# Layer-1 attention start-up moved into the last value-projection unit: early scores, row maxima, exponentials and first probability transpose across PE, ACT, DVE and Pool

A Trainium2 kernel in raw Bass, reviewed for correctness before it was run.

## The reference

~~~python
import math
import jax, jax.numpy as jnp
from jax import lax
import numpy as np
D_MODEL = 1024
BATCH = 1
SEQ = 256
DEPTH = 2
N_HEADS = 16
HEAD_DIM = D_MODEL // N_HEADS
ROPE_THETA = 10000.0
N_MIXERS = 2
DN_ALPHA = (2 * DEPTH) ** 0.25
DN_BETA = (8 * DEPTH) ** -0.25
LN_EPS = 1e-5
NEG = -1e30
FORCE = 1e9
NSA_KV_GROUPS = 4
NSA_HPG = N_HEADS // NSA_KV_GROUPS
NSA_KV_DIM = NSA_KV_GROUPS * HEAD_DIM
NSA_CMP_LEN = 32
NSA_CMP_STRIDE = 16
NSA_CMP_HIDDEN = 256
NSA_SEL_BLOCK = 64
NSA_SEL_TOPN = 16
NSA_WINDOW = 512
NSA_QB = 64
NSA_IN_DIM = D_MODEL + 6 * NSA_KV_DIM + 3 * N_HEADS
MOBA_BLOCK = 256
MOBA_TOPK = 3
MOBA_QB = 16
MOBA_IN_DIM = 3 * D_MODEL
N_EXPERTS = 16
N_GROUPS = 4
EXPERTS_PER_GROUP = N_EXPERTS // N_GROUPS
TOP_K = 2
D_EXPERT = 512
N_NSA_LAYERS = (DEPTH + 1) // 2
N_MOBA_LAYERS = DEPTH // 2
kernel_name = 'nsa_moba_interleaved_grouped_moe_deepnorm'
def layer_norm(x, g, b):
    xf = x.astype(jnp.float32)
    mu = xf.mean(-1, keepdims=True)
    var = jnp.mean(jnp.square(xf - mu), -1, keepdims=True)
    return ((xf - mu) * lax.rsqrt(var + LN_EPS) * g.astype(jnp.float32) + b.astype(jnp.float32)).astype(x.dtype)
def rope_tables(pos):
    inv = 1.0 / (ROPE_THETA ** (jnp.arange(0, HEAD_DIM, 2, dtype=jnp.float32) / HEAD_DIM))
    ang = pos.astype(jnp.float32)[:, None] * inv[None, :]
    return jnp.cos(ang), jnp.sin(ang)
def apply_rope(x, cos, sin):
    x1, x2 = jnp.split(x.astype(jnp.float32), 2, axis=-1)
    return jnp.concatenate([x1 * cos - x2 * sin, x2 * cos + x1 * sin], axis=-1).astype(x.dtype)
def _split_heads(t, n):
    B, S, _ = t.shape
    return t.reshape(B, S, n, HEAD_DIM).transpose(0, 2, 1, 3)
def _merge_chunks(o):
    nc, B, H, qb, dh = o.shape
    return o.transpose(1, 0, 3, 2, 4).reshape(B, nc * qb, H * dh)
def nsa_mixer(h, w_in, w_out, cmp_k_w1, cmp_k_w2, cmp_v_w1, cmp_v_w2, cmp_k_pos, cmp_v_pos):
    B, S, _ = h.shape
    G, HPG, dh = NSA_KV_GROUPS, NSA_HPG, HEAD_DIM
    L, STR, SB, W, QB = NSA_CMP_LEN, NSA_CMP_STRIDE, NSA_SEL_BLOCK, NSA_WINDOW, NSA_QB
    n_cmp = (S - L) // STR + 1
    n_sel = S // SB
    top_n = min(NSA_SEL_TOPN, n_sel)
    scale = dh ** -0.5
    proj = h @ w_in
    splits = np.cumsum([D_MODEL] + [NSA_KV_DIM] * 6).tolist()
    q, kc_raw, vc_raw, ks, vs, kw, vw, gates = jnp.split(proj, splits, axis=-1)
    cos, sin = rope_tables(jnp.arange(S))
    q = apply_rope(_split_heads(q, N_HEADS), cos, sin).reshape(B, G, HPG, S, dh)
    ks = apply_rope(_split_heads(ks, G), cos, sin)
    kw = apply_rope(_split_heads(kw, G), cos, sin)
    vs = _split_heads(vs, G)
    vw = _split_heads(vw, G)
    win_idx = jnp.arange(n_cmp)[:, None] * STR + jnp.arange(L)[None, :]
    cmp_end = win_idx[:, -1]
    def compress(t, pos_emb, w1, w2):
        blocks = _split_heads(t, G)[:, :, win_idx] + pos_emb
        return jax.nn.gelu(blocks.reshape(B, G, n_cmp, L * dh) @ w1) @ w2
    ccos, csin = rope_tables(cmp_end)
    kc = apply_rope(compress(kc_raw, cmp_k_pos, cmp_k_w1, cmp_k_w2), ccos, csin)
    vc = compress(vc_raw, cmp_v_pos, cmp_v_w1, cmp_v_w2)
    ci = jnp.arange(n_cmp)[:, None]
    sj = jnp.arange(n_sel)[None, :]
    overlap = ((ci * STR < (sj + 1) * SB) & (ci * STR + L > sj * SB)).astype(jnp.float32)
    ks_blk = ks.reshape(B, G, n_sel, SB, dh)
    vs_blk = vs.reshape(B, G, n_sel, SB, dh)
    pad = ((0, 0), (0, 0), (W, 0), (0, 0))
    kw_pad = jnp.pad(kw, pad)
    vw_pad = jnp.pad(vw, pad)
    bi = jnp.arange(B)[:, None, None, None]
    gi = jnp.arange(G)[None, :, None, None]
    blk_ids = jnp.arange(n_sel)
    def chunk(c):
        s0 = c * QB
        tq = s0 + jnp.arange(QB)
        qc = lax.dynamic_slice_in_dim(q, s0, QB, axis=3)
        sc = jnp.einsum('bghqd,bgnd->bghqn', qc, kc, preferred_element_type=jnp.float32) * scale
        cmask = cmp_end[None, :] <= tq[:, None]
        pc = jax.nn.softmax(jnp.where(cmask, sc, NEG), axis=-1) * cmask
        o_cmp = jnp.einsum('bghqn,bgnd->bghqd', pc.astype(vc.dtype), vc)
        imp = jnp.einsum('bghqn,nj->bgqj', pc, overlap)
        jq = s0 // SB
        forced = (blk_ids == 0) | (blk_ids == jq) | (blk_ids == jq - 1)
        imp = jnp.where(blk_ids > jq, NEG, jnp.where(forced, FORCE, imp))
        _, sel = lax.top_k(imp, top_n)
        kg = ks_blk[bi, gi, sel].reshape(B, G, QB, top_n * SB, dh)
        vg = vs_blk[bi, gi, sel].reshape(B, G, QB, top_n * SB, dh)
        kpos = (sel[..., None] * SB + jnp.arange(SB)).reshape(B, G, QB, top_n * SB)
        smask = (kpos <= tq[None, None, :, None])[:, :, None]
        ss = jnp.einsum('bghqd,bgqkd->bghqk', qc, kg, preferred_element_type=jnp.float32) * scale
        ps = jax.nn.softmax(jnp.where(smask, ss, NEG), axis=-1)
        o_slc = jnp.einsum('bghqk,bgqkd->bghqd', ps.astype(vg.dtype), vg)
        kwc = lax.dynamic_slice_in_dim(kw_pad, s0, W + QB, axis=2)
        vwc = lax.dynamic_slice_in_dim(vw_pad, s0, W + QB, axis=2)
        wpos = s0 - W + jnp.arange(W + QB)
        wmask = (wpos[None, :] <= tq[:, None]) & (wpos[None, :] > tq[:, None] - W) & (wpos[None, :] >= 0)
        sw = jnp.einsum('bghqd,bgkd->bghqk', qc, kwc, preferred_element_type=jnp.float32) * scale
        pw = jax.nn.softmax(jnp.where(wmask, sw, NEG), axis=-1)
        o_win = jnp.einsum('bghqk,bgkd->bghqd', pw.astype(vwc.dtype), vwc)
        return o_cmp, o_slc, o_win
    o_cmp, o_slc, o_win = lax.map(chunk, jnp.arange(S // QB))
    def heads(o):
        return _merge_chunks(o.reshape(-1, B, N_HEADS, QB, dh)).reshape(B, S, N_HEADS, dh)
    g = jax.nn.sigmoid(gates).reshape(B, S, 3, N_HEADS, 1)
    o = g[:, :, 0] * heads(o_cmp) + g[:, :, 1] * heads(o_slc) + g[:, :, 2] * heads(o_win)
    return o.reshape(B, S, D_MODEL) @ w_out
def moba_mixer(h, w_in, w_out):
    B, S, _ = h.shape
    BLK, QB, dh, H = MOBA_BLOCK, MOBA_QB, HEAD_DIM, N_HEADS
    nb = -(-S // BLK)
    s_pad = nb * BLK
    top_k = min(MOBA_TOPK, nb)
    n_g = top_k * BLK
    scale = dh ** -0.5
    q, k, v = jnp.split(h @ w_in, 3, axis=-1)
    cos, sin = rope_tables(jnp.arange(S))
    q = apply_rope(_split_heads(q, H), cos, sin)
    k = apply_rope(_split_heads(k, H), cos, sin)
    v = _split_heads(v, H)
    padw = ((0, 0), (0, 0), (0, s_pad - S), (0, 0))
    k_blk = jnp.pad(k, padw).reshape(B, H, nb, BLK, dh)
    v_blk = jnp.pad(v, padw).reshape(B, H, nb, BLK, dh)
    k_mean = k_blk.astype(jnp.float32).mean(axis=3)
    bi = jnp.arange(B)[:, None, None, None]
    hi = jnp.arange(H)[None, :, None, None]
    blk_ids = jnp.arange(nb)
    def chunk(c):
        s0 = c * QB
        tq = s0 + jnp.arange(QB)
        cb = s0 // BLK
        qc = lax.dynamic_slice_in_dim(q, s0, QB, axis=2)
        gsc = jnp.einsum('bhqd,bhnd->bhqn', qc.astype(jnp.float32), k_mean)
        gsc = jnp.where(blk_ids < cb, gsc, NEG)
        _, sel = lax.top_k(gsc, top_k)
        valid = jnp.repeat(sel < cb, BLK, axis=-1)
        kg = k_blk[bi, hi, sel].reshape(B, H, QB, n_g, dh)
        vg = v_blk[bi, hi, sel].reshape(B, H, QB, n_g, dh)
        ko = k_blk[:, :, cb]
        vo = v_blk[:, :, cb]
        omask = (cb * BLK + jnp.arange(BLK))[None, :] <= tq[:, None]
        sg = jnp.einsum('bhqd,bhqkd->bhqk', qc, kg, preferred_element_type=jnp.float32) * scale
        so = jnp.einsum('bhqd,bhkd->bhqk', qc, ko, preferred_element_type=jnp.float32) * scale
        s = jnp.concatenate([jnp.where(valid, sg, NEG), jnp.where(omask, so, NEG)], axis=-1)
        p = jax.nn.softmax(s, axis=-1).astype(v.dtype)
        return (jnp.einsum('bhqk,bhqkd->bhqd', p[..., :n_g], vg)
                + jnp.einsum('bhqk,bhkd->bhqd', p[..., n_g:], vo))
    o = lax.map(chunk, jnp.arange(S // QB))
    return _merge_chunks(o) @ w_out
def grouped_moe(h, router_w, router_bias, w_gate, w_up, w_down):
    B, S, D = h.shape
    xt = h.reshape(B * S, D)
    scores = jax.nn.sigmoid((xt @ router_w).astype(jnp.float32))
    biased = scores + router_bias.astype(jnp.float32)
    grp = biased.reshape(-1, N_GROUPS, EXPERTS_PER_GROUP)
    grp_score = lax.top_k(grp, 2)[0].sum(-1)
    _, g_sel = lax.top_k(grp_score, 1)
    emask = jnp.repeat(jnp.arange(N_GROUPS)[None, :] == g_sel, EXPERTS_PER_GROUP, axis=-1)
    _, e_sel = lax.top_k(jnp.where(emask, biased, NEG), TOP_K)
    w_sel = jnp.take_along_axis(scores, e_sel, axis=-1)
    w_sel = w_sel / w_sel.sum(-1, keepdims=True)
    gate = jnp.einsum('tk,tke->te', w_sel, jax.nn.one_hot(e_sel, N_EXPERTS, dtype=jnp.float32)).astype(xt.dtype)
    out = jnp.zeros_like(xt)
    for e in range(N_EXPERTS):
        he = jax.nn.silu(xt @ w_gate[e]) * (xt @ w_up[e])
        out = out + (he @ w_down[e]) * gate[:, e:e + 1]
    return out.reshape(B, S, D)
def setup_inputs(seed: int = 0) -> dict:
    key = jax.random.key(seed)
    ks = jax.random.split(key, 18)
    f32 = jnp.float32
    nrm = lambda k, shape, s: jax.random.normal(k, shape, f32) * s
    beta = DN_BETA
    KV = NSA_KV_DIM
    nsa_col = np.concatenate([np.ones(D_MODEL), np.ones(KV), np.full(KV, beta), np.ones(KV),
                              np.full(KV, beta), np.ones(KV), np.full(KV, beta),
                              np.ones(3 * N_HEADS)]).astype(np.float32)
    moba_col = np.concatenate([np.ones(2 * D_MODEL), np.full(D_MODEL, beta)]).astype(np.float32)
    cmp_in = NSA_CMP_LEN * HEAD_DIM
    return {
        'x': jax.random.normal(ks[0], (BATCH, SEQ, D_MODEL), f32),
        'nsa_w_in': nrm(ks[1], (N_NSA_LAYERS, D_MODEL, NSA_IN_DIM), D_MODEL ** -0.5) * jnp.asarray(nsa_col),
        'nsa_w_out': nrm(ks[2], (N_NSA_LAYERS, D_MODEL, D_MODEL), D_MODEL ** -0.5 * beta),
        'nsa_cmp_k_w1': nrm(ks[3], (N_NSA_LAYERS, cmp_in, NSA_CMP_HIDDEN), cmp_in ** -0.5),
        'nsa_cmp_k_w2': nrm(ks[4], (N_NSA_LAYERS, NSA_CMP_HIDDEN, HEAD_DIM), NSA_CMP_HIDDEN ** -0.5),
        'nsa_cmp_v_w1': nrm(ks[5], (N_NSA_LAYERS, cmp_in, NSA_CMP_HIDDEN), cmp_in ** -0.5),
        'nsa_cmp_v_w2': nrm(ks[6], (N_NSA_LAYERS, NSA_CMP_HIDDEN, HEAD_DIM), NSA_CMP_HIDDEN ** -0.5 * beta),
        'nsa_cmp_k_pos': nrm(ks[7], (N_NSA_LAYERS, NSA_CMP_LEN, HEAD_DIM), 0.1),
        'nsa_cmp_v_pos': nrm(ks[8], (N_NSA_LAYERS, NSA_CMP_LEN, HEAD_DIM), 0.1),
        'moba_w_in': nrm(ks[9], (N_MOBA_LAYERS, D_MODEL, MOBA_IN_DIM), D_MODEL ** -0.5) * jnp.asarray(moba_col),
        'moba_w_out': nrm(ks[10], (N_MOBA_LAYERS, D_MODEL, D_MODEL), D_MODEL ** -0.5 * beta),
        'router_w': nrm(ks[11], (D_MODEL, N_EXPERTS), D_MODEL ** -0.5),
        'router_bias': nrm(ks[12], (N_EXPERTS,), 0.01),
        'moe_w_gate': nrm(ks[13], (DEPTH, N_EXPERTS, D_MODEL, D_EXPERT), D_MODEL ** -0.5),
        'moe_w_up': nrm(ks[14], (DEPTH, N_EXPERTS, D_MODEL, D_EXPERT), D_MODEL ** -0.5),
        'moe_w_down': nrm(ks[15], (DEPTH, N_EXPERTS, D_EXPERT, D_MODEL), D_EXPERT ** -0.5 * beta),
        'ln_g': 1.0 + nrm(ks[16], (DEPTH, 2, D_MODEL), 0.05),
        'ln_b': nrm(ks[17], (DEPTH, 2, D_MODEL), 0.05),
    }
def reference(x, nsa_w_in, nsa_w_out, nsa_cmp_k_w1, nsa_cmp_k_w2, nsa_cmp_v_w1, nsa_cmp_v_w2,
              nsa_cmp_k_pos, nsa_cmp_v_pos, moba_w_in, moba_w_out, router_w, router_bias,
              moe_w_gate, moe_w_up, moe_w_down, ln_g, ln_b):
    for layer in range(DEPTH):
        j = layer // N_MIXERS
        if layer % N_MIXERS == 0:
            mix = nsa_mixer(x, nsa_w_in[j], nsa_w_out[j], nsa_cmp_k_w1[j], nsa_cmp_k_w2[j],
                            nsa_cmp_v_w1[j], nsa_cmp_v_w2[j], nsa_cmp_k_pos[j], nsa_cmp_v_pos[j])
        else:
            mix = moba_mixer(x, moba_w_in[j], moba_w_out[j])
        x = layer_norm(DN_ALPHA * x + mix, ln_g[layer, 0], ln_b[layer, 0])
        ffn = grouped_moe(x, router_w, router_bias, moe_w_gate[layer], moe_w_up[layer], moe_w_down[layer])
        x = layer_norm(DN_ALPHA * x + ffn, ln_g[layer, 1], ln_b[layer, 1])
    return x
_drawn_inputs = setup_inputs
def setup_inputs(seed=0):
    import zlib
    import numpy as np
    out = dict(_drawn_inputs(seed))
    spreads = {}
    factors = {'nsa_cmp_k_w1': 3.705, 'nsa_cmp_k_w2': 3.61, 'nsa_cmp_k_pos': 8.0, 'nsa_cmp_v_pos': 3.051}
    for name, (base, spread) in spreads.items():
        noise = np.random.default_rng([zlib.crc32(name.encode()), seed]).standard_normal(out[name].shape)
        drawn = base * np.exp(spread * noise) if base else spread * noise
        out[name] = __import__('jax').numpy.asarray(drawn.astype(out[name].dtype))
    for name, factor in factors.items():
        out[name] = (out[name] * factor).astype(out[name].dtype)
    return out
~~~

## The kernel before

This version passed the check below.

Parts that the change does not touch are left out, as marked.

~~~python
from collections import namedtuple
from contextlib import ExitStack
import numpy as np
import concourse.bass as bass
from concourse import mybir
F32 = mybir.dt.float32
F32R = mybir.dt.float32r
BF16 = mybir.dt.bfloat16
I32 = mybir.dt.int32
ALU = mybir.AluOpType
ACT = mybir.ActivationFunctionType
AX = mybir.AxisListType
P = 128
D, S = 1024, 256
T = S // P
KJ = D // P
H, DH = 16, 64
G, HPG = 4, 4
UNIT = 512
NEG = -1e30
ALPHA = 4.0 ** 0.25
EPS = 1e-5
CL, CS = 32, 16
NC = (S - CL) // CS + 1
CH = 256
E, EG = 16, 4
FE = 512
FJ = FE // P
PAIRS = E // 2
SLOTS = 64
ROUNDS = S // SLOTS
WBUF = 3
SLOT = 8
DUOS = PAIRS // 2
CONST = {}
# ... lines 36 to 41 left out
NCONST = _at
def constants():
# ... lines 44 to 67 left out
    put("ccos", np.tile(cos, (G, 1)))
    put("csin", np.tile(sin, (G, 1)))
# ... lines 70 to 77 left out
def build(nc, x, consts, w_in0, w_out0, cmp_kw1, cmp_kw2, cmp_vw1, cmp_vw2, cmp_kpos, cmp_vpos,
          w_in1, w_out1, router_w, router_b, w_gate, w_up, w_down, ln_g, ln_b, ln_cols, out):
    ctx = ExitStack()
    with ctx:
        def sb(name, shape, dt=F32):
            return ctx.enter_context(nc.sbuf_tensor(name, shape, dt))
        def sb_twice(name, shape):
            with nc.sbuf_tensor(name + "_r", shape, F32R) as rounded:
                pass
            return sb(name, shape), rounded
        def sem(name):
            return ctx.enter_context(nc.semaphore(name))
        slot_r = []
        for n in range(SLOT):
            with ExitStack() as room:
                if n:
                    room.enter_context(nc.sbuf_tensor(f"below_slot{n}", [P, n, KJ * UNIT], F32))
                slot_r.append(room.enter_context(nc.sbuf_tensor(f"slot{n}_r", [P, KJ * UNIT], F32R)))
# ... lines 96 to 99 left out
        X = sb("X", [P, T, D])
# ... lines 101 to 114 left out
        ps = ctx.enter_context(nc.psum_tensor("ps", [P, 8, 512], F32))
# ... lines 116 to 125 left out
        OT = [R6[:, 1536 + j * S:1536 + (j + 1) * S] for j in range(6)] + [R5[:, 2560 + j * S:2560 + (j + 1) * S] for j in range(2)]
        R6r = R56r[:, 3 * D:6 * D]
        OT_HI = [R6r[:, 1536 + j * S:1536 + (j + 1) * S] for j in range(6)]
        OT_LO = [R2r[:, j * S:(j + 1) * S] for j in range(6)]
# ... lines 130 to 132 left out
        WO_HI = [[flat[0][:, 0], flat[0][:, 1], flat[1][:, 0], flat[1][:, 1], wh[:, 0], flat[0][:, 2], flat[0][:, 3]],
                 [flat[1][:, 2], flat[1][:, 3], wh[:, 1], wh[:, 2], wl[:, 0], wl[:, 1], wl[:, 2]]]
        PIECED = 6
        WO_AT = [0] * 2 + [1] + [2, 1, 1] * 2 + [1] * 3
        WO = [(w, j) for w in range(2) for j in range(PIECED)]
        OT2 = [R6[:, 1536 + u * 512:2048 + u * 512] for u in range(3)] + [R5[:, 2560:3072]]
        parts = lambda v: [v[:, n * UNIT:(n + 1) * UNIT] for n in range(v.shape[1] // UNIT)]
        FIRST_HI = [parts(R3r[:, :]) + parts(R4r[:, 0:D]) + parts(R56r[:, 5 * D:6 * D]),
                    parts(R2r[:, :]) + parts(R56r[:, 2 * D:3 * D]) + parts(R56r[:, 5 * D:6 * D])]
        Y = R4[:, :].rearrange("p (a c) -> p a c", a=T)
# ... lines 143 to 147 left out
        PR = [R5[:, n * 1024:(n + 1) * 1024] for n in range(2)]
        PT = [R6[:, 0:1024].rearrange("p (a x) -> p a x", a=2),
# ... lines 150 to 171 left out
        Y_BANK, LOGITS = [4, 5, 6, 5], [4, 7]
        Pm = wh[:, 0].rearrange("p (a e c) -> p a e c", a=T, e=4)
        GP = R4[:, 3 * FE:4 * FE].rearrange("p (a e c) -> p a e c", a=T, e=4)
# ... lines 175 to 177 left out
        posT = tiny(2 * 16).rearrange("p (w m) -> p w m", w=2)
        sums = tiny(24).rearrange("p (m a s) -> p m a s", m=3, a=2)
        nmax = tiny(16).rearrange("p (m a s) -> p m a s", m=2, a=2)
        coef = tiny(24).rearrange("p (m a s) -> p m a s", m=3, a=2)
        bst = tiny(T * 12).rearrange("p (a h s) -> p a h s", a=T, h=2)
# ... lines 183 to 218 left out
        LS = namedtuple("LS", "xt xh xt_sb proj rope_mul roped copied tr tr_copied s_done mx exp coef scaled "
                              "pt pt_sb pv ot_sb mix ln_in")
        L = LS(*(sem(n) for n in LS._fields))
        base = [LS(*[0] * len(LS._fields)),
                LS(xt=4, xh=4, xt_sb=4, proj=11, rope_mul=8, roped=8, copied=7, tr=8, tr_copied=8, s_done=12, mx=12, exp=12,
                   coef=12, scaled=12, pt=12, pt_sb=12, pv=12, ot_sb=8, mix=4, ln_in=32)]
        gates_t, gates_t_sb = sem("gates_t"), sem("gates_t_sb")
        kcvc_t, stat_done, gelu, hg_t, hgt_sb, w2_done, kc_rope, kc_add, kct, kct_sb, v_blocks = (
            sem(n) for n in "kcvc_t stat_done gelu hg_t hgt_sb w2_done kc_rope kc_add kct kct_sb v_blocks".split())
        c_scored, c_less, c_exp, c_scaled, c_t, c_t_sb = (sem(f"cmp_{n}") for n in "scored less exp scaled t t_sb".split())
        LN = namedtuple("LN", "stats rstd x_ready")
        N = LN(*(sem(f"ln_{n}") for n in LN._fields))
        def ready(k, t, w):
            return 2 * (k * T + t) + w + 1
        RT = namedtuple("RT", "scaled stats y_sb grw xt xt_sb logits fixed score sel pos hot table over xp xl ln_in")
        R = RT(*(sem(f"route_{n}") for n in RT._fields))
        rbase = [RT(*[0] * len(RT._fields)), RT(scaled=1, stats=4, y_sb=4, grw=1, xt=4, xt_sb=4, logits=T, fixed=T, score=T, sel=T, pos=T, hot=1, table=1, over=1,
                                               xp=2 * T, xl=2 * T, ln_in=32)]
        RD = namedtuple("RD", "gate_part gate_done up_done gathered onehot gp silu h xe xa gt gsum ht ht_sb y0 y y_hi y_lo comb")
        main = RD(*(sem(f"{n}_main") for n in RD._fields))
        XD = namedtuple("XD", "w " + " ".join(f for f in RD._fields if f != "gate_part") + " shift")
        spare = [XD(*(sem(f"{n}_more{l}") for n in XD._fields)) for l in range(2)]
        NSA_COLS = [1024, 1536, 2048, 0, 512]
        ROPE0 = [2, 0]
        ROPED = [8, 8]
        LAST = [11, 12]
        U0 = [0, 7]
        OUT = [5, 6, 13, 14]
        STREAM = ([("unit", 0), ("unit", 1), ("unit", 2), ("cmp", 0), ("cmp", 1), ("unit", 3), ("unit", 4), ("unit", 5),
                   ("unit", 6)] + [("moe", n) for n in range(6 * PAIRS)] + [("unit", u) for u in range(7, 15)]
                  + [("moe", 6 * PAIRS + n) for n in range(6 * PAIRS)])
        AT = {what: c for c, what in enumerate(STREAM)}
        LASTROUND = 6 * PAIRS - 6
        EARLY = (SLOT + 1, SLOT + 2)
# ... lines 253 to 265 left out
        SLOT_OF, BEFORE = places_of_stream()
        in_halves = lambda what: what[0] != "moe" or what[1] % (6 * PAIRS) >= LASTROUND or what[1] % (6 * PAIRS) in EARLY
        in_quarters = lambda what: what[0] == "moe" and what[1] % (6 * PAIRS) in EARLY
        def in_slot(what):
            n = SLOT_OF[AT[what]]
            return ring[:, n] if n < SLOT else extra
        def landing(what, h):
            c = AT[what]
            n = sum(1 + in_quarters(STREAM[b]) for b in range(c + 1)
                    if SLOT_OF[b] == SLOT_OF[c] and (h == 0 or in_halves(STREAM[b])))
            return landed[SLOT_OF[c]][h], 16 * n
        def wait_consumed(eng, what):
# ... lines 278 to 283 left out
            elif n in OUT:
                l, w = divmod(OUT.index(n), 2)
                eng.wait_ge(L.mix, base[l].mix + T + w + 1)
            elif n in U0:
                l = U0.index(n)
                eng.wait_ge(L.proj, base[l].proj + T)
            else:
                eng.wait_ge(w_lo, chunk(n, KJ - 1) + 1)
        GATES = 4 * KJ
        chunk = lambda u, j: (u - 1) * KJ + j if u < 5 else GATES + 1 + (u - 8) * KJ + j
        def first_lo_at(l, j):
            return slot_r[SLOT_OF[AT[("unit", U0[l])]]][:, j * UNIT:(j + 1) * UNIT]
        def wait_buffer(eng, c):
            c -= WBUF
            if c < 0:
                return
            if c == GATES:
                eng.wait_ge(L.proj, 11)
                return
            l, v, j = (0, c // KJ, c % KJ) if c < GATES else (1, (c - GATES - 1) // KJ, (c - GATES - 1) % KJ)
            if j == KJ - 1:
                eng.wait_ge(L.proj, base[l].proj + 2 * (v + 2))
            else:
                eng.wait_ge(w_used, (4 * l + v) * (KJ - 1) + j + 1)
        def ropes(l, n):
            return max(0, min(n + 1 - ROPE0[l], ROPED[l]))
        def copies(l, n):
            return min(n + 1, 6) + (n >= 10) if l == 0 else max(0, n + 1 - 8)
        ITEMS = [12, 8]
        tile_of = lambda l, m: min(m % 3, 1) if l == 0 else m % T
        keys = lambda l, m: (tile_of(l, m) + 1) * P
        segs = lambda l, m: UNIT // keys(l, m) if l == 0 else 2
        def probs(l, m):
            n = 2 * segs(l, m) * keys(l, m)
            v = R6[:, 512:1024] if n == 512 else PR[m % 2] if l == 0 else PR[m // 2 % 2]
            return v.rearrange("p (a s k) -> p a s k", a=2, s=segs(l, m))
        def heads_of(l, m):
            if l:
                return range(m // T * 2, m // T * 2 + 2)
            g, r = divmod(m, 3)
            return range(2 * g, 2 * g + 2) if r == 0 else range(2 * g + r - 1, 2 * g + r)
        def probs_t(l, m):
            return R6[:, 0:512].rearrange("p (a x) -> p a x", a=2) if l and m % T == 0 else PT[m % 2]
        def score_bank(l, m):
            return 2 * (m % 2) if l == 0 or m != 1 else 6
        def wo_lo_at(w, j):
            return slot_r[SLOT_OF[AT[("unit", OUT[w])]]][:, j * UNIT:(j + 1) * UNIT]
        def wo_chunks(l, m):
            first = sum(WO_AT[:m])
            return list(enumerate(WO))[first:first + WO_AT[m]] if l == 0 else []
        block = ctx.enter_context(nc.Block())
        @block.sync
        def _(sp):
            def unit_src(u):
                if u < 5:
# ... lines 339 to 433 left out
            for l in range(2):
                B, C = base[l], rbase[l]
# ... lines 436 to 439 left out
                for n in range(ahead):
                    load_expert(6 * PAIRS * l + n)
                sp.wait_ge(L.pt, B.pt + ITEMS[l])
                load_ln(2 * l, L.ln_in)
                for n in range(ahead, SLOT + 1):
# ... lines 445 to 458 left out
            sp.dma_start(out[0:P, :], X[:, 0]).then_inc(out_done, 16)
            sp.wait_ge(L.scaled, base[1].scaled + ITEMS[1] + 1)
            sp.dma_start(out[P:S, UNIT:D], X[:, 1, UNIT:D]).then_inc(out_done, 16)
            sp.wait_ge(N.x_ready, ready(3, 1, 0))
# ... lines 463 to 469 left out
        V = [R4[:, 0:D].rearrange("p (a c) -> p a c", a=T), R4[:, :].rearrange("p (a c) -> p a c", a=T)]
        kT = R3[:, :].rearrange("p (j t) -> p j t", t=S)
        @block.tensor
        def _(pe):
            mm, tp = nc.tensor.matmul, nc.tensor.transpose
            def transpose_tile(a, signal, bank, wait):
                for w in range(2):
                    wait(w)
                    for jj in range(4):
                        j = 4 * w + jj
                        last = tp(ps[:, bank + w, jj * P:(jj + 1) * P], X[:, a, j * P:(j + 1) * P], ident)
                    last.then_inc(signal, 1)
            def keep_warm(bank, n):
                for _ in range(n):
                    mm(ps[:, bank, :], identb[:, :], bc(causalb[:, :], 1, 4), start=True, stop=True, skip_group_check=True)
            def project(l, i):
                B = base[l]
                n = 2 * i
                if n >= 4:
                    if ropes(l, n - 3):
                        pe.wait_ge(L.rope_mul, B.rope_mul + ropes(l, n - 3))
                    if copies(l, n - 3):
                        pe.wait_ge(L.copied, B.copied + copies(l, n - 3))
                for j in range(KJ):
                    c = chunk(U0[l] + i, j)
                    if l and i == 5 and j == KJ - 1:
                        scores(1, 0)
                        scores(1, 1)
                    pe.wait_ge(w_lo, c + 1)
                    for a in range(T):
                        to, tok = ps[:, (n + a) % 4, :], slice(a * P, (a + 1) * P)
                        mm(to, xh[:, j, tok], wh[:, c % WBUF], start=(j == 0), stop=False)
                        mm(to, xh[:, j, tok], wl[:, c % WBUF], start=False, stop=False)
                        last = mm(to, xl[:, j, tok], wh[:, c % WBUF], start=False, stop=(j == KJ - 1))
                        if j == KJ - 1:
                            last.then_inc(L.proj, 1)
                    if j < KJ - 1:
                        last.then_inc(w_used, 1)
            def project_first(l):
                B = base[l]
                for a in range(T):
                    for j in range(KJ):
                        if j % 4 == 0:
                            pe.wait_ge(L.xt_sb, B.xt_sb + 2 * a + j // 4 + 1)
                        if a == 0:
                            pe.wait_ge(first_lo, KJ * l + j + 1)
                        to, tok = ps[:, a, :], slice(a * P, (a + 1) * P)
                        mm(to, xh[:, j, tok], FIRST_HI[l][j], start=(j == 0), stop=False)
                        mm(to, xh[:, j, tok], first_lo_at(l, j), start=False, stop=False)
                        last = mm(to, xl[:, j, tok], FIRST_HI[l][j], start=False, stop=(j == KJ - 1))
                        if j == KJ - 1:
                            last.then_inc(L.proj, 1)
                        if a == 0 and j == (6, 4)[l]:
# ... lines 523 to 526 left out
            def transpose_roped(l, r):
                B = base[l]
# ... lines 529 to 538 left out
            def scores(l, m):
                B = base[l]
                t, n, many = tile_of(l, m), keys(l, m), segs(l, m)
                if m == 0:
                    pe.wait_ge(L.tr_copied, B.tr_copied + (5, 8)[l])
# ... lines 544 to 549 left out
                if m >= 2:
                    pe.wait_ge(L.exp, B.exp + m - 1)
                half_ = [slice(64 * a, 64 * a + 64) for a in range(2)]
                to = [ps[:, score_bank(l, m) + a, 0:many * n].rearrange("p (s k) -> p s k", s=many) for a in range(2)]
                for a in range(2):
                    mm(to[a][:, :, t * P:n], identb[:, :], bc(causalb[:, :], 1, many), start=True, stop=False, skip_group_check=True)
# ... lines 556 to 563 left out
            def transpose_probs(l, m):
                B = base[l]
                pe.wait_ge(L.scaled, B.scaled + m + 1)
                if m >= 1:
                    pe.wait_ge(L.pt_sb, B.pt_sb + m)
                p = probs(l, m)
                blocks = keys(l, m) // P
                for a in range(2):
                    for x in range(segs(l, m)):
                        for k in range(blocks):
                            at = (x * blocks + k) * P
                            last = tp(ps[:, 4 + a, at:at + P], p[:, a, x, k * P:(k + 1) * P], ident)
                last.then_inc(L.pt, 1)
            def times_v(l, m):
                B = base[l]
# ... lines 579 to 582 left out
                if m == 0 and l == 0:
                    pe.wait_ge(c_less, 1)
                pt = probs_t(l, m)
                half_ = [slice(64 * a, 64 * a + 64) for a in range(2)]
                if l == 0:
# ... lines 588 to 590 left out
                    for b in range(2):
                        for k in range(min(r, 1) + 1):
                            for a in range(2):
                                if r == 0:
                                    p, at = pt[:, a].rearrange("p (i b c) -> p i b c", i=2, b=2)[:, :, b], bank[half_[a], :, 0:P]
                                else:
                                    p, at = pt[:, a, (2 * b + k) * P:(2 * b + k + 1) * P], bank[half_[a], r - 1, P:S]
                                last = mm(at, value(k, b, a), p, start=(r == 0 and b == 0), stop=False, skip_group_check=True)
                    if r:
# ... lines 600 to 605 left out
                else:
                    for i, jq in enumerate(heads_of(1, m)):
                        for k in range(r + 1):
                            for a in range(2):
                                last = mm(ps[half_[a], 6 + g % 2, i * S + r * P:i * S + (r + 1) * P],
                                          V[1][:, k, 128 * jq + 64 * a:128 * jq + 64 * a + DH],
                                          pt[:, a, ((r + 1) * i + k) * P:((r + 1) * i + k + 1) * P],
                                          start=(r == 0 and i == 0), stop=False, skip_group_check=True)
                last.then_inc(L.pv, 1)
            def compressed_scores():
                pe.wait_ge(kct_sb, 1)
                pe.wait_ge(v_blocks, 1)
                for a in range(2):
                    mm(ps[:, 6 + a, 0:T * P], identb[:, :], bc(cmaskb[:, :, :], 2, H // 2), start=True, stop=False,
                       skip_group_check=True)
                for t in range(T):
                    for jq in range(H // 2):
                        for a in range(2):
                            h, g = slice(64 * a, 64 * a + 64), 2 * (jq // 4) + a
                            at = t * P + jq * CS
                            last = mm(ps[:, 6 + a, at:at + CS], qT[h, jq, t * P:(t + 1) * P], kcT[h, g * CS:(g + 1) * CS],
                                      start=False, stop=True, skip_group_check=True)
                last.then_inc(c_scored, 1)
            def compressed_probs_transposed():
                pe.wait_ge(c_scaled, 1)
                for u in range(2):
                    for t in range(T):
                        at = (t * 2 + u) * P
                        last = tp(ps[:, 7, u * S + t * P:u * S + (t + 1) * P], Pc[:, at:at + P], ident)
                last.then_inc(c_t, 1)
            def attention(l):
                n = ITEMS[l]
                for m in range(n + 3):
                    if m < n:
                        if l == 0 or m >= T:
                            scores(l, m)
                    elif m < n + T:
                        pe.wait_ge(L.exp, base[l].exp + m - 1)
                        for w in range(2):
                            seed(2 * (m - n) + w, m - n, w, False)
                    else:
                        mix_out(l, 0, 0, range(0, 6))
                    if l == 0 and m == 1:
                        compressed_scores()
                    if 2 <= m < n + 2:
                        transpose_probs(l, m - 2)
                    if l == 0 and m == 3:
                        compressed_probs_transposed()
                    if m >= 3:
                        times_v(l, m - 3)
            def mix_out(l, a, w, js):
                B, u = base[l], OUT[2 * l + w]
                if l == 0 and a == 0 and w == 0 and js.start == 0:
                    pe.wait_ge(wo_lo, len(WO))
                pieces = PIECED if l == 0 else 0
                for j in js:
                    if a == 0 and w == 0:
                        pe.wait_ge(L.ot_sb, B.ot_sb + j + 1)
                    if a == 0 and j >= pieces and (j == pieces or j % 4 == 0):
                        pe.wait_ge(*landing(("unit", u), j // 4))
                    to, tok = ps[:, 2 * a + w, :], slice(a * P, (a + 1) * P)
                    if j >= pieces:
                        last = mm(to, OT[j][:, tok], in_slot(("unit", u))[:, j * UNIT:(j + 1) * UNIT],
                                  start=False, stop=(j == KJ - 1), skip_group_check=True)
                    else:
                        mm(to, OT_HI[j][:, tok], WO_HI[w][j], start=False, stop=False, skip_group_check=True)
                        mm(to, OT_HI[j][:, tok], wo_lo_at(w, j), start=False, stop=False, skip_group_check=True)
                        last = mm(to, OT_LO[j][:, tok], WO_HI[w][j], start=False, stop=False, skip_group_check=True)
                if j == KJ - 1:
                    last.then_inc(L.mix, 1)
# ... lines 676 to 844 left out
            for l in range(2):
                B, C = base[l], rbase[l]
# ... lines 847 to 954 left out
        def _(act):
# ... lines 956 to 962 left out
            def tr_copy(l, r):
                B = base[l]
# ... lines 965 to 991 left out
                    silu(rd)
                    act.wait_ge(rd.gsum, n + 1)
                    act.wait_ge(rd.y0, n + 1)
                    scale_y(rd, 0)
                    act.wait_ge(rd.y, n + 1)
                    scale_y(rd, 1)
                    if i // 2 + 1 < DUOS:
                        part = 2 * (i % 2) + 1
                        act.wait_ge(rd.gathered, 4 * g + 4 + part + 1)
                        copy_rows(rd, XeT[(i // 2 + 1) % 2], 1, range(2 * part, 2 * part + 2), 4 * SLOTS)
                return most
            def spare_round(rd, rho):
                with act.Fori(0, PAIRS) as i:
                    n1 = act.snap(i + PAIRS * rho + 1)
                    act.wait_ge(rd.gathered, 2 * n1)
                    copy_rows(rd, XeT[0], 3, range(4, 8), 2 * SLOTS)
                    act.wait_ge(rd.gate_done, n1)
                    silu(rd)
                    act.wait_ge(rd.gsum, n1)
                    act.wait_ge(rd.y0, n1)
                    scale_y(rd, 0)
                    act.wait_ge(rd.y, n1)
                    scale_y(rd, 1)
            for l in range(2):
                B, C = base[l], rbase[l]
                def x_hi(a, ws=range(2)):
                    for w in ws:
                        n = 2 * a + w
                        act.wait_ge(L.xt, B.xt + n + 1)
                        copy(xh[:, 4 * w:4 * w + 4, a * P:(a + 1) * P], ps[:, n, :].rearrange("p (j t) -> p j t", j=4)
                             ).then_inc(L.xh, 1)
                def first_unit_hi(js=range(KJ)):
                    for j in js:
                        if l == 0 and j == 0:
                            act.wait_ge(first_in, 16)
                        elif l == 0 and j == 2:
                            act.wait_ge(*landing(("unit", 0), 0))
                        elif j % 4 == 0:
                            act.wait_ge(*landing(("unit", U0[l]), j // 4))
                        copy(FIRST_HI[l][j], in_slot(("unit", U0[l]))[:, j * UNIT:(j + 1) * UNIT]).then_inc(first_hi, 1)
                if l == 0:
                    x_hi(0, (0,))
                    first_unit_hi(range(0, 1))
                    x_hi(0, (1,))
                    first_unit_hi(range(1, KJ))
                else:
                    first_unit_hi()
                    x_hi(0)
                x_hi(1)
                if l == 0:
                    for i in range(1, 5):
# ... lines 1043 to 1062 left out
                    tr_copy(0, 4)
                    tr_copy(0, 5)
                    act.wait_ge(hg_t, 1)
                    copy(hgT, ps[:, 7, 0:2 * P].rearrange("p (k c) -> p k c", k=2)[:, :, 0:64]).then_inc(hgt_sb, 1)
                    for k in range(2):
                        copy(vcols[:, k].rearrange("p u (i c) -> p u i c", i=4),
                             bc(ps[:, 7, k * P + 64:(k + 1) * P].rearrange("p (u c) -> p u c", u=2), 2, 4)).then_inc(hgt_sb, 1)
                    act.wait_ge(gates_t, 1)
                    copy(gate_T, ps[:, 2, 0:S]).then_inc(gates_t_sb, 1)
                    act.wait_ge(L.proj, B.proj + 11)
                    nc.scalar.activation(gates, ps[:, 2, S:S + 128].rearrange("p (a h) -> p a h", a=T)[:, :, 0:3 * H],
                                         ACT.Sigmoid).then_inc(L.copied, 1)
                    tr_copy(0, 6)
                    tr_copy(0, 7)
                    act.wait_ge(kct, 1)
                    copy(kcT, ps[:, 7, 256:320]).then_inc(kct_sb, 1)
                else:
                    def values(c):
                        act.wait_ge(L.proj, B.proj + 9 + c)
                        copy(V[1][:, c % 2, (c // 2) * UNIT:(c // 2 + 1) * UNIT], ps[:, c % 4, :]).then_inc(L.copied, 1)
                    for i in range(1, 6):
                        for j in range(KJ):
                            split_hi(7 + i, j)
                            if i >= 2 and j in (1, 2):
                                tr_copy(1, 2 * (i - 2) + j - 1)
                            if i == 5 and j in (4, 6):
                                values(j // 2 - 2)
                n = ITEMS[l]
                for m in range(n):
                    act.wait_ge(L.mx, B.mx + m + 1)
                    if m >= 2 and (l == 0 or m % T == 0):
                        act.wait_ge(L.pt, B.pt + m - 1)
                    if m >= 4 and l and m % T:
                        act.wait_ge(L.pt, B.pt + m - 3)
                    k = keys(l, m)
                    for a in range(2):
                        for x in range(segs(l, m)):
                            last = nc.scalar.activation(probs(l, m)[:, a, x], ps[:, score_bank(l, m) + a, x * k:(x + 1) * k], ACT.Exp,
                                                        bias=nmax[:, m % 2, a, x:x + 1],
                                                        accum_out=sums[:, m % 3, a, x:x + 1])
                    last.then_inc(L.exp, 1)
                    for _, (w, j) in wo_chunks(l, m):
                        act.wait_ge(*landing(("unit", OUT[w]), j // 4))
                        copy(WO_HI[w][j], in_slot(("unit", OUT[w]))[:, j * UNIT:(j + 1) * UNIT]).then_inc(wo_hi, 1)
                    if l == 0 and m == 1:
                        act.wait_ge(c_less, 1)
                        nc.scalar.activation(Pc, Pc, ACT.Exp).then_inc(c_exp, 1)
                def rows_copy(a, w):
                    if (a, w) == (1, 1):
                        act.wait_ge(L.mix, B.mix + 4)
                    else:
                        act.wait_ge(R.stats, C.stats + 2 * a + w + 1)
                    copy(Y[:, a, w * UNIT:(w + 1) * UNIT], ps[:, 2 * a + w, :]).then_inc(R.y_sb, 1)
                def rows_transposed(a, w):
                    n = 2 * a + w
                    act.wait_ge(R.xt, C.xt + n + 1)
                    copy(yT[:, 4 * w:4 * w + 4, a * P:(a + 1) * P], ps[:, Y_BANK[n], :].rearrange("p (j t) -> p j t", j=4)
                         ).then_inc(R.xt_sb, 1)
                def rows_hi(a, w):
                    c = slice(64 * w, 64 * w + 64)
                    act.wait_ge(N.x_ready, ready(2 * l, a, w))
                    if a == 0 and w == 0:
                        act.wait_ge(L.mix, B.mix + 3)
                    copy(Xp[0][:, a, :, c], X[:, a].rearrange("p (c j) -> p j c", j=KJ)[:, :, c]).then_inc(R.xp, 1)
                def score(a):
                    act.wait_ge(R.fixed, C.fixed + a + 1)
# ... lines 1129 to 1150 left out
                if l == 1:
                    act.wait_ge(R.scaled, C.scaled + 2)
                    nc.scalar.activation(X[:, 1, UNIT:2 * UNIT], ps[:, 7, :], ACT.Identity, bias=less, scale=rstd[:, 1:2]
                                         ).then_inc(R.y_sb, 1)
        @block.gpsimd
        def _(pool):
# ... lines 1157 to 1187 left out
            for l in range(2):
                B, C = base[l], rbase[l]
                for r in range(8):
# ... lines 1191 to 1193 left out
                    if l == 0 and r == 7:
                        pool.wait_ge(kc_rope, 1)
                        n = 64
                        tt(kcr[0:n, :].rearrange("p (u c) -> p u c", u=2), bc(kca[0:n, :], 1, 2), bc(kcb[0:n, :], 1, 2),
                           ALU.add).then_inc(kc_add, 1)
                for m in range(ITEMS[l]):
                    pool.wait_ge(L.coef, B.coef + m + 1)
                    tt(probs(l, m), probs(l, m), bc(coef[:, m % 3, :, 0:segs(l, m)], 3, keys(l, m)), ALU.mult).then_inc(L.scaled, 1)
                    for n, (w, j) in wo_chunks(l, m)[:1]:
                        pool.wait_ge(wo_hi, n + 1)
# ... lines 1204 to 1239 left out
        def _(dve):
# ... lines 1241 to 1274 left out
            def rope(l, r):
                B = base[l]
# ... lines 1277 to 1300 left out
            def attention_max(l, m):
                B = base[l]
                dve.wait_ge(L.s_done, B.s_done + m + 1)
                n, bank = segs(l, m), score_bank(l, m)
                nc.vector.tensor_reduce(nmax[:, m % 2, :, 0:n],
                                        ps[:, bank:bank + 2, 0:n * keys(l, m)].rearrange("p a (s k) -> p a s k", s=n),
                                        AX.X, ALU.max, negate=True).then_inc(L.mx, 1)
            def compressed_less_max():
                dve.wait_ge(c_scored, 1)
# ... lines 1310 to 1327 left out
            def coefficients(l, m):
                B = base[l]
                dve.wait_ge(L.exp, B.exp + m + 1)
                if m >= 3:
                    dve.wait_ge(L.scaled, B.scaled + m - 2)
                c = coef[:, m % 3, :, 0:segs(l, m)]
                last = nc.vector.reciprocal(c, sums[:, m % 3, :, 0:segs(l, m)])
                if l == 0:
                    step(last)
                    heads = heads_of(0, m)
                    g = gates[:, tile_of(0, m), H:3 * H].rearrange("p (b u a i) -> p u a i b", b=2, u=2, a=2)
                    c4 = c.rearrange("p a (i b) -> p a i b", b=2)
                    last = tt(c4, c4, g[:, heads[0] // 4, :, heads[0] % 4:heads[0] % 4 + len(heads)], ALU.mult)
                last.then_inc(L.coef, 1)
            def collect(l, m):
                B = base[l]
# ... lines 1344 to 1427 left out
            def fix_logits(l, a):
                C = rbase[l]
# ... lines 1430 to 1506 left out
            for l in range(2):
                B, C = base[l], rbase[l]
# ... lines 1509 to 1528 left out
                        nc.vector.memset(gate_w[:, b, :, :, 3 * H:64].bitcast(F32), 0.0)
                    tt(both, ident[:, 0:64], ident[:, 64:128], ALU.add)
                    tt(gate_w[:, :, :, 1, 0:3 * H], wgt.rearrange("p (b j) c -> p b j c", b=2), gate_w[:, :, :, 0, 0:3 * H], ALU.subtract).then_inc(w_lo, 1)
                    for r in (6, 7):
                        rope(0, r)
                    dve.wait_ge(w2_done, 1)
                    n = 64
                    rope_mul(ps[0:n, 6, 0:DH], kca[0:n, :], kcb[0:n, :], const("ccos")[0:n, :], const("csin")[0:n, :]
                             ).then_inc(kc_rope, 1)
                    for a in range(2):
                        last = ts(vblk[:, :, a * DH:(a + 1) * DH], ps[:, 6, DH:3 * DH].rearrange("p (u c) -> p u c", u=2),
                                  const("side")[:, a:a + 1], None, ALU.mult)
                    last.then_inc(v_blocks, 1)
                    dve.wait_ge(L.copied, 7)
                    for t in range(T):
                        last = ts(gates[:, t, 0:H], gates[:, t, 0:H], const("valid")[:, t:t + 1], None, ALU.mult)
                    step(last)
                else:
                    for i in range(1, 6):
                        if i == 5:
                            fold_weights(1)
                        for j in range(KJ):
                            split_lo(7 + i, j)
                            if 1 <= i <= 4 and j in (2, 5):
                                rope(1, 2 * (i - 1) + j // 5)
                if l == 0:
                    fold_weights(0)
                n = ITEMS[l]
                for m in range(n + 4):
                    if m < n:
                        attention_max(l, m)
                    if 1 <= m <= n:
                        coefficients(l, m - 1)
                    if l == 1 and m == 1:
                        for c in (2, 3):
                            dve.wait_ge(L.proj, B.proj + 9 + c)
                            copy(V[1][:, c % 2, UNIT:2 * UNIT], ps[:, c, :]).then_inc(L.copied, 1)
                    if l == 0 and m == 1:
                        compressed_less_max()
                    if 2 <= m < n + 2:
                        dve.wait_ge(L.pt, B.pt + m - 1)
                        copy(probs_t(l, m - 2), ps[:, 4:6, 0:segs(l, m - 2) * keys(l, m - 2)]).then_inc(L.pt_sb, 1)
                    if l == 0 and m == 2:
                        compressed_scale()
                    if l == 0 and m == 3:
                        compressed_copy()
                    for c, (w, j) in wo_chunks(l, m - 1)[1:] if 1 <= m <= n else []:
                        dve.wait_ge(wo_hi, c + 1)
                        tt(wo_lo_at(w, j), in_slot(("unit", OUT[w]))[:, j * UNIT:(j + 1) * UNIT], WO_HI[w][j],
                           ALU.subtract).then_inc(wo_lo, 1)
                    if m >= 4:
                        collect(l, m - 4)
                half_stats(0, 0, 0, L.mix, B.mix + 1).then_inc(R.stats, 1)
                half_stats(0, 1, 0, L.mix, B.mix + 2).then_inc(R.stats, 1)
                dve.wait_ge(R.stats, C.stats + 2)
                layer_norm(2 * l, 0, 0, L.ln_in, B.ln_in + 32, copied=C.y_sb)
                half_stats(1, 0, 2, L.mix, B.mix + 3).then_inc(R.stats, 1)
                fix_logits(l, 0)
                choose(C, 0)
# ... lines 1588 to 1625 left out
def kernel(**inputs):
# ... lines 1627 to 1644 left out
    for name, v in arrays.items():
        v = np.ascontiguousarray(v)
        feed[f"in_{name}"] = v
        args.append(nc.dram_tensor(f"in_{name}", v.shape, mybir.dt.from_np(v.dtype), kind="ExternalInput").ap())
    args.append(nc.dram_tensor("out", (S, D), F32, kind="ExternalOutput").ap())
# ... lines 1650 to 1653 left out
~~~

## The change

The change overlaps the start of layer 1's attention with the last projection unit. PE issues scores for items 0, 1 and 2 between the chunks of unit i == 5 and transposes item 0's probabilities before the last chunk. ACT evacuates the first two value tiles sooner and runs two exponentials inside the weight-split loop. DVE takes the first two row maxima there and computes the first coefficients, so the regular layer-1 loops start at item 2 on ACT and DVE and item 3 for scores on PE.

~~~diff
--- before.py
+++ after.py
@@ -309,8 +309,9 @@
             return max(0, min(n + 1 - ROPE0[l], ROPED[l]))
         def copies(l, n):
             return min(n + 1, 6) + (n >= 10) if l == 0 else max(0, n + 1 - 8)
         ITEMS = [12, 8]
+        EARLY_SCORES = [2, 4, 6]
         tile_of = lambda l, m: min(m % 3, 1) if l == 0 else m % T
         keys = lambda l, m: (tile_of(l, m) + 1) * P
         segs = lambda l, m: UNIT // keys(l, m) if l == 0 else 2
         def probs(l, m):
@@ -491,11 +492,13 @@
                     if copies(l, n - 3):
                         pe.wait_ge(L.copied, B.copied + copies(l, n - 3))
                 for j in range(KJ):
                     c = chunk(U0[l] + i, j)
-                    if l and i == 5 and j == KJ - 1:
-                        scores(1, 0)
-                        scores(1, 1)
+                    if l and i == 5:
+                        if j in EARLY_SCORES:
+                            scores(1, EARLY_SCORES.index(j))
+                        if j == KJ - 1:
+                            transpose_probs(1, 0)
                     pe.wait_ge(w_lo, c + 1)
                     for a in range(T):
                         to, tok = ps[:, (n + a) % 4, :], slice(a * P, (a + 1) * P)
                         mm(to, xh[:, j, tok], wh[:, c % WBUF], start=(j == 0), stop=False)
@@ -636,9 +639,9 @@
             def attention(l):
                 n = ITEMS[l]
                 for m in range(n + 3):
                     if m < n:
-                        if l == 0 or m >= T:
+                        if l == 0 or m >= len(EARLY_SCORES):
                             scores(l, m)
                     elif m < n + T:
                         pe.wait_ge(L.exp, base[l].exp + m - 1)
                         for w in range(2):
@@ -646,9 +649,9 @@
                     else:
                         mix_out(l, 0, 0, range(0, 6))
                     if l == 0 and m == 1:
                         compressed_scores()
-                    if 2 <= m < n + 2:
+                    if (2, 3)[l] <= m < n + 2:
                         transpose_probs(l, m - 2)
                     if l == 0 and m == 3:
                         compressed_probs_transposed()
                     if m >= 3:
@@ -1013,8 +1016,21 @@
                     act.wait_ge(rd.y, n1)
                     scale_y(rd, 1)
             for l in range(2):
                 B, C = base[l], rbase[l]
+                def exponentials(m):
+                    act.wait_ge(L.mx, B.mx + m + 1)
+                    if m >= 2 and (l == 0 or m % T == 0):
+                        act.wait_ge(L.pt, B.pt + m - 1)
+                    if m >= 4 and l and m % T:
+                        act.wait_ge(L.pt, B.pt + m - 3)
+                    k = keys(l, m)
+                    for a in range(2):
+                        for x in range(segs(l, m)):
+                            last = nc.scalar.activation(probs(l, m)[:, a, x], ps[:, score_bank(l, m) + a, x * k:(x + 1) * k], ACT.Exp,
+                                                        bias=nmax[:, m % 2, a, x:x + 1],
+                                                        accum_out=sums[:, m % 3, a, x:x + 1])
+                    last.then_inc(L.exp, 1)
                 def x_hi(a, ws=range(2)):
                     for w in ws:
                         n = 2 * a + w
                         act.wait_ge(L.xt, B.xt + n + 1)
@@ -1084,24 +1100,14 @@
                         for j in range(KJ):
                             split_hi(7 + i, j)
                             if i >= 2 and j in (1, 2):
                                 tr_copy(1, 2 * (i - 2) + j - 1)
+                            if i == 5 and j in (0, 1):
+                                values(j)
                             if i == 5 and j in (4, 6):
-                                values(j // 2 - 2)
-                n = ITEMS[l]
-                for m in range(n):
-                    act.wait_ge(L.mx, B.mx + m + 1)
-                    if m >= 2 and (l == 0 or m % T == 0):
-                        act.wait_ge(L.pt, B.pt + m - 1)
-                    if m >= 4 and l and m % T:
-                        act.wait_ge(L.pt, B.pt + m - 3)
-                    k = keys(l, m)
-                    for a in range(2):
-                        for x in range(segs(l, m)):
-                            last = nc.scalar.activation(probs(l, m)[:, a, x], ps[:, score_bank(l, m) + a, x * k:(x + 1) * k], ACT.Exp,
-                                                        bias=nmax[:, m % 2, a, x:x + 1],
-                                                        accum_out=sums[:, m % 3, a, x:x + 1])
-                    last.then_inc(L.exp, 1)
+                                exponentials(j // 2 - 2)
+                for m in range(T * l, ITEMS[l]):
+                    exponentials(m)
                     for _, (w, j) in wo_chunks(l, m):
                         act.wait_ge(*landing(("unit", OUT[w]), j // 4))
                         copy(WO_HI[w][j], in_slot(("unit", OUT[w]))[:, j * UNIT:(j + 1) * UNIT]).then_inc(wo_hi, 1)
                     if l == 0 and m == 1:
@@ -1550,17 +1556,20 @@
                         for j in range(KJ):
                             split_lo(7 + i, j)
                             if 1 <= i <= 4 and j in (2, 5):
                                 rope(1, 2 * (i - 1) + j // 5)
+                            if i == 5 and j in (3, 5):
+                                attention_max(1, j // 2 - 1)
+                    coefficients(1, 0)
                 if l == 0:
                     fold_weights(0)
                 n = ITEMS[l]
-                for m in range(n + 4):
+                for m in range(T * l, n + 4):
                     if m < n:
                         attention_max(l, m)
                     if 1 <= m <= n:
                         coefficients(l, m - 1)
-                    if l == 1 and m == 1:
+                    if l == 1 and m == 3:
                         for c in (2, 3):
                             dve.wait_ge(L.proj, B.proj + 9 + c)
                             copy(V[1][:, c % 2, UNIT:2 * UNIT], ps[:, c, :]).then_inc(L.copied, 1)
                     if l == 0 and m == 1:
~~~

## The check

The check is the build for the chip, then a run in the instruction-level simulator with its race detector on. The run must end, and the outputs must be finite and agree with the reference within bounds. The ways it can end:

A. it passes
B. a data race: two accesses to the same memory (SBUF, PSUM or DRAM) that nothing orders, a PSUM bank conflict among them
C. a semaphore race: a wait that different increments can meet, or an increment or clear that is not ordered with a wait and can change what the wait sees
D. deadlock or hang: instructions wait on each other for ever, whether the build finds the cycle, the simulator stops, or the run times out
E. NaN or inf turns up in an output or on the way
F. wrong values: finite, but they differ from the reference by more than the check allows
G. a read of memory that was never written or still holds another tile's data, or an access out of bounds
H. the build refuses the kernel: no space, an operand or instruction that the hardware rules do not allow, or a check of the builder such as low-precision accumulation
I. the chip stops the program with an error

## The review, before the run

**Early section, project(1, 5).** Unit i = 5 has n = 10, so its outputs are banks 2 and 3. Unit i = 4 left value tiles c = 0, 1 in banks 0 and 1.

- `scores(1, 0)` at j = 2 uses banks 0/1. It needs `tr_copied` + 8 and the copies from `values(0)` and `values(1)`. ACT makes those copies at j = 0, 1 and the last `tr_copy` at j = 2. `split_hi` up to j = 2 needs only buffers used by unit i = 4, so there is no cycle.
- `attention_max(1, 0)` runs on DVE after `split_lo(12, 3)`. PE reaches `scores(1, 0)` needing only `w_lo` of j = 0, 1. Safe.
- `exponentials(0)` follows `split_hi(12, 4)`, which needs chunk j = 1 used. Safe.
- `scores(1, 1)` at j = 4 goes to banks 6/7. Its maximum comes after `split_lo(12, 5)` and its exponential after `split_hi(12, 6)`, which needs chunk j = 3. Safe.
- `scores(1, 2)` at j = 6 reuses banks 0/1 and waits for `B.exp + 1`, which ACT gives at j = 4. That exponential follows the maximum of item 0. Safe.
- `transpose_probs(1, 0)` at j = 7 waits for `scaled` + 1, which needs `coefficients(1, 0)` after DVE's `split_lo(12, 7)`. That needs `split_hi(12, 7)`, whose buffer was released by chunk j = 4. Safe.

**Counts.** PE issues scores 0–2 early and 3–7 in `attention`. Transposes are 0 early and 1–7 from m = 3. ACT runs exponentials 0, 1 and then 2–7. DVE takes maxima 0, 1 and then 2–7, and coefficients 0 and then 1–7. Each gives eight increments, as before.

**Probability buffers.** Item 0 writes `R6[:, 512:1024]`, which item 2 rewrites after `L.pt` + 1. Item 1 writes `PR[0]`. The rope work that could share these regions is finished by `tr_copied` + 8, which precedes the scores. `nmax` is indexed m % 2, and DVE's write for item 2 follows `s_done` + 3, itself after exponential 0. `sums` and `coef` rotate over three. No concern.

**Value tiles c = 2, 3.** This place deserves the least trust. The tiles finish in banks 2 and 3 when `L.proj` reaches `B.proj + 11` and `+ 12`. DVE evacuates them with `copy(V[1][:, c % 2, UNIT:2 * UNIT], ps[:, c, :])`. `score_bank(1, 3)` is 2 * (3 % 2) = 2, so `scores(1, 3)` overwrites exactly those two banks.

Before the change the copies stood at m == 1 of the DVE loop, ahead of `attention_max(1, 2)` and `attention_max(1, 3)`. Now they stand under `if l == 1 and m == 3`. In that trip `attention_max(l, m)` comes first and waits for `B.s_done + m + 1`, which is `B.s_done + 4`. Only `scores(1, 3)` gives that fourth increment, since the early scores give three.

The part of `scores` with its bank-release waits is not shown. The visible waits do not order the old copies before `scores(1, 3)`. `L.exp` + 2 goes back to `attention_max(1, 1)`, and `scaled` + 1 goes back to `coefficients(1, 0)`. Both precede the old copies on DVE. The earlier version passed the race detector, so PE must hold an explicit wait, most likely `L.copied` at `B.copied + 4`, before item 3.

With that wait the cycle closes:

- PE holds `scores(1, 3)` until DVE has copied both tiles.
- DVE holds those copies behind `attention_max(1, 3)`.
- `attention_max(1, 3)` waits for `scores(1, 3)`.

ACT can finish `exponentials(2)` and then stops on `mx` + 4. Pool can scale items 1 and 2 and then stops. Nobody else supplies the missing `copied` increments: ACT gives only c = 0, 1. A wait placed anywhere earlier, at item 2 or ahead of `attention(1)`, blocks as well. Without any wait, the scores would destroy the values before they are read, so passing is not plausible.

**Numerics.** The arithmetic of each item is unchanged. Shapes, dtypes and allocation are unchanged too.

A 2%, B 4%, C 1%, D 89%, E 1%, F 2%, G 1%, H 0%, I 0%.

Forecast: D

## The result

The version deadlocked.

~~~text
DeadlockException: Deadlock detected!
simulate(): machine quiescent with 29 timeline(s) still parked — deadlock:
  core 0 I-2805: parked on SemWait { wait: SyncWait { sync_type: semaphore, id: 144, ant_name: Some("copied"), wait_mode: sem_ge_imm, wait_value: Some(11), wait_reg: None }, receive_overhead_ns: 12 }
  core 0 I-301: parked on SemWait { wait: SyncWait { sync_type: semaphore, id: 152, ant_name: Some("pt"), wait_mode: sem_ge_imm, wait_value: Some(20), wait_reg: None }, receive_overhead_ns: 0 }
  core 0 I-4521: parked on DeviceAcquire { device: Engine { engine: Activation, component: WAIT_STAGE }, role: OTHER, parts: DeviceParts { mask: 65535, mode: 0 } }
  core 0 I-4521: parked on SemWait { wait: SyncWait { sync_type: semaphore, id: 148, ant_name: Some("mx"), wait_mode: sem_ge_imm, wait_value: Some(16), wait_reg: None }, receive_overhead_ns: 8 }
  core 0 I-4522: parked on DeviceAcquire { device: Engine { engine: Activation, component: WAIT_STAGE }, role: OTHER, parts: DeviceParts { mask: 65535, mode: 0 } }
  core 0 I-4523: parked on DeviceAcquire { device: Engine { engine: Activation, component: WAIT_STAGE }, role: OTHER, parts: DeviceParts { mask: 65535, mode: 0 } }
  core 0 I-4524: parked on DeviceAcquire { device: Engine { engine: Activation, component: WAIT_STAGE }, role: OTHER, parts: DeviceParts { mask: 65535, mode: 0 } }
  core 0 I-4526: parked on DeviceAcquire { device: Engine { engine: Activation, component: WAIT_STAGE }, role: OTHER, parts: DeviceParts { mask: 65535, mode: 0 } }
  core 0 I-4890: parked on SemWait { wait: SyncWait { sync_type: semaphore, id: 150, ant_name: Some("coef"), wait_mode: sem_ge_imm, wait_value: Some(15), wait_reg: None }, receive_overhead_ns: 35 }
  core 0 I-4892: parked on DeviceAcquire { device: Engine { engine: Pool, component: WAIT_STAGE }, role: OTHER, parts: DeviceParts { mask: 65535, mode: 0 } }
  core 0 I-4894: parked on DeviceAcquire { device: Engine { engine: Pool, component: WAIT_STAGE }, role: OTHER, parts: DeviceParts { mask: 65535, mode: 0 } }
  core 0 I-4896: parked on DeviceAcquire { device: Engine { engine: Pool, component: WAIT_STAGE }, role: OTHER, parts: DeviceParts { mask: 65535, mode: 0 } }
  core 0 I-4898: parked on DeviceAcquire { device: Engine { engine: Pool, component: WAIT_STAGE }, role: OTHER, parts: DeviceParts { mask: 65535, mode: 0 } }
  core 0 I-4900: parked on DeviceAcquire { device: Engine { engine: Pool, component: WAIT_STAGE }, role: OTHER, parts: DeviceParts { mask: 65535, mode: 0 } }
[cut]
~~~

## The repair

A later version passed the same check. Against the failing version:

~~~diff
--- before.py
+++ after.py
@@ -1562,19 +1562,19 @@
                     coefficients(1, 0)
                 if l == 0:
                     fold_weights(0)
                 n = ITEMS[l]
                 for m in range(T * l, n + 4):
                     if m < n:
                         attention_max(l, m)
                     if 1 <= m <= n:
                         coefficients(l, m - 1)
-                    if l == 1 and m == 3:
+                    if l == 1 and m == 2:
                         for c in (2, 3):
                             dve.wait_ge(L.proj, B.proj + 9 + c)
                             copy(V[1][:, c % 2, UNIT:2 * UNIT], ps[:, c, :]).then_inc(L.copied, 1)
                     if l == 0 and m == 1:
                         compressed_less_max()
                     if 2 <= m < n + 2:
                         dve.wait_ge(L.pt, B.pt + m - 1)
                         copy(probs_t(l, m - 2), ps[:, 4:6, 0:segs(l, m - 2) * keys(l, m - 2)]).then_inc(L.pt_sb, 1)
                     if l == 0 and m == 2:
~~~

## Why

**The fault.** Two lines in DVE's layer-1 loop are in the wrong order relative to PE's. The copies that empty banks 2 and 3 now stand under `if l == 1 and m == 3`. In that same trip, `attention_max(l, m)` comes first. It reads the scores of item 3, and PE will not produce them until those banks are empty.

**PE in code order.**
- `EARLY_SCORES = [2, 4, 6]` puts `scores(1, 0)` to `scores(1, 2)` inside `project(1, 5)`.
- `transpose_probs(1, 0)` follows, then the last chunk, which finishes the value tiles in banks 2 and 3.
- `attention(1)` does nothing in trips 0 to 2, because scores start at `len(EARLY_SCORES)` and transposes and `times_v` start at 3.
- Trip 3 then calls `scores(1, 3)`, whose bank is 2 * (3 % 2) = 2.

**DVE in code order.** The loop starts at `T * l` = 2.
- Trip 2: `attention_max(1, 2)`, `coefficients(1, 1)`, and the copy of item 0's transposed probabilities.
- Trip 3: `attention_max(1, 3)`, `coefficients(1, 2)`, and only then the two copies that raise `L.copied`.

**The tool's numbers.** Layer 1 starts from `copied=7`, `mx=12`, `coef=12` and `pt=12`.
- `copied` >= 11 is 7 + 4, all four value tiles. ACT's `values(0)` and `values(1)` bring it to 9, and the missing two are DVE's copies.
- `mx` >= 16 is 12 + 3 + 1, the wait of `exponentials(3)`. `attention_max(1, 3)` has therefore not completed. ACT runs in order, so `mx` has reached 15 and `attention_max(1, 2)` is done.
- `coef` >= 15 is 12 + 2 + 1, Pool's wait for item 2. `coefficients(1, 1)` is done; `coefficients(1, 2)`, which sits behind `attention_max(1, 3)`, is not.
- `pt` >= 20 is 12 + 8, SP's `sp.wait_ge(L.pt, B.pt + ITEMS[l])`. It is a bystander.

The cycle follows. The wait on `copied` holds PE at or before `scores(1, 3)`. The copies it needs stand behind `attention_max(1, 3)`. That call does `dve.wait_ge(L.s_done, B.s_done + m + 1)`, which is 12 + 4 = 16, and only `scores(1, 3)` supplies the fourth increment.

**The repair.** It changes one line, `m == 3` to `m == 2`. The copies now follow `attention_max(1, 2)`, whose scores PE issues at j = 6 without needing these copies. Their own wait, `B.proj + 9 + c`, is met when `project(1, 5)` ends. They raise `copied` to 11 before DVE asks for item 3. This is a cure: PE keeps its wait, so the scores of item 3 still cannot overwrite values that have not been copied.

The old position, `m == 1`, could not have stayed. The loop now begins at 2, so the copies would never have been issued.

All other lines of the change stand in the version that passed: the early scores, `exponentials`, the early `values`, the early maxima and `coefficients(1, 0)`. They are not at fault in themselves.

**Not settled.** The line that waits for `copied` >= 11 is among those left out. No printed wait in `project` asks for it, since `copies(1, 7)` is 0. Because `mx` stopped short of 16, it lies at or before `scores(1, 3)`. Because the repair passes, it lies after `project(1, 5)`. DVE's own parked wait is not in the part of the tool list shown; it is deduced from the code.

## On a chip

It would hang on a chip too, since no engine can supply the missing increments whatever the timing. The Trainium skill's page Debugging Trainium Hangs lists an unsatisfiable set of semaphore waits as a usual cause of kernel hangs. No chip run is shown.

## The review in hindsight

The review was right in letter and in cause. The deciding step was to set the moved copies against the call ahead of them in the same trip: `attention_max(l, m)` at m = 3 waits for the fourth `s_done`, while the early scores give only three. It then inferred the wait it could not see. The earlier version passed the race detector and no visible wait protected banks 2 and 3, so some explicit wait had to exist, most likely at `B.copied + 4`. The tool shows exactly that value, 11.

One sentence is wrong: "Pool can scale items 1 and 2 and then stops". Pool parks on `coef` >= 15, which is item 2. DVE issues `coefficients(l, m - 1)` for item 2 in trip 3, behind `attention_max(1, 3)`, so Pool gets only as far as item 1. Listing trip 3 in code order would have shown it. The slip does not touch the cycle.

Its places marked safe in the early section hold up, because the repair keeps all of them and passes.

## What to carry to other kernels

When a loop's start is peeled into earlier code, recheck each side action tied to a trip number: its old trip may no longer run, and its new trip may put it behind a wait that depends on it. List, for one trip, every wait and increment in code order on each engine, and ask whether the increment that frees a bank stands after a wait for the bank's next contents. Here a bank-freeing copy placed one trip too late, behind the reduction of the scores that reuse the bank, stopped PE and DVE and, behind them, ACT, Pool and SP, and moving it one trip earlier was the whole cure.
